# A change to a kernel

A Trainium2 kernel in Tile. Each change is traced through the code before it is run; then its result is given, and at the end why.

## The inputs

From the reference program:

~~~python
D_MODEL = 2048
BATCH = 1
SEQ = 512
DEPTH = 1
CHUNK = 64
N_META = 16
Q_BLOCK = 128
EPS = 1e-6
NEG_BIG = -1e30
MLA_HEADS = 8
Q_LORA = 512
KV_LORA = 512
NOPE_DIM = 128
ROPE_DIM = 64
V_DIM = 128
ROPE_THETA = 10000.0
SB_HEADS = 8
SB_HEAD_DIM = 128
A_WIDTH = MLA_HEADS * V_DIM
B_WIDTH = SB_HEADS * SB_HEAD_DIM
IN_SPLITS = (Q_LORA, KV_LORA, ROPE_DIM, B_WIDTH, B_WIDTH, B_WIDTH, D_MODEL, D_MODEL)
IN_COLS = sum(IN_SPLITS)
PEER_HEADS = 8
PEER_NKEYS = 128
PEER_N_EXPERTS = PEER_NKEYS * PEER_NKEYS
PEER_TOPK = 16
PEER_QDIM = 256
PEER_HALF = PEER_QDIM // 2
PEER_BLOCK = 128
kernel_name = "hybrid_mla_stickbreaking_peer_block"
_drawn_inputs = setup_inputs
def setup_inputs(seed: int = 0) -> dict:
    key = jax.random.key(seed)
    ks = jax.random.split(key, 20)
    f32 = jnp.float32
    def nrm(k, shape, scale):
        return jax.random.normal(k, shape, f32) * scale
    def gain(k, shape):
        return 1.0 + 0.05 * jax.random.normal(k, shape, f32)
    offsets = jax.random.randint(ks[1], (BATCH, 1), 0, 64) * CHUNK
    positions = (offsets + jnp.arange(SEQ, dtype=jnp.int32)[None, :]).astype(jnp.int32)
    return {
        "x": nrm(ks[0], (BATCH, SEQ, D_MODEL), 1.0),
        "positions": positions,
        "meta_tokens": nrm(ks[2], (N_META, D_MODEL), 1.0),
        "norm_mix_g": gain(ks[3], (DEPTH, D_MODEL)),
        "w_in": nrm(ks[4], (DEPTH, D_MODEL, IN_COLS), D_MODEL ** -0.5),
        "mla_q_norm_g": gain(ks[5], (DEPTH, Q_LORA)),
        "mla_w_uq": nrm(ks[6], (DEPTH, Q_LORA, MLA_HEADS * (NOPE_DIM + ROPE_DIM)), Q_LORA ** -0.5),
        "mla_kv_norm_g": gain(ks[7], (DEPTH, KV_LORA)),
        "mla_w_uk": nrm(ks[8], (DEPTH, KV_LORA, MLA_HEADS * NOPE_DIM), KV_LORA ** -0.5),
        "mla_w_uv": nrm(ks[9], (DEPTH, KV_LORA, MLA_HEADS * V_DIM), KV_LORA ** -0.5),
        "w_branch_a": nrm(ks[10], (DEPTH, A_WIDTH, D_MODEL), A_WIDTH ** -0.5),
        "w_branch_b": nrm(ks[11], (DEPTH, B_WIDTH, D_MODEL), B_WIDTH ** -0.5),
        "w_out": nrm(ks[12], (DEPTH, D_MODEL, D_MODEL), D_MODEL ** -0.5),
        "norm_ffn_g": gain(ks[13], (DEPTH, D_MODEL)),
        "peer_w_q": nrm(ks[14], (DEPTH, D_MODEL, PEER_HEADS * PEER_QDIM), D_MODEL ** -0.5),
        "peer_sub_keys": nrm(ks[15], (DEPTH, PEER_HEADS, 2, PEER_NKEYS, PEER_HALF), PEER_HALF ** -0.5),
        "peer_u": nrm(ks[16], (DEPTH, PEER_N_EXPERTS, D_MODEL), D_MODEL ** -0.5),
        "peer_v": nrm(ks[17], (DEPTH, PEER_N_EXPERTS, D_MODEL), 0.2),
        "final_norm_g": gain(ks[18], (D_MODEL,)),
    }
def setup_inputs(seed=0):
    import zlib
    import numpy as np
    out = dict(_drawn_inputs(seed))
    spreads = {}
    factors = {'mla_q_norm_g': 8.0, 'mla_kv_norm_g': 7.213, 'norm_ffn_g': 8.0}
    for name, (base, spread) in spreads.items():
        noise = np.random.default_rng([zlib.crc32(name.encode()), seed]).standard_normal(out[name].shape)
        drawn = base * np.exp(spread * noise) if base else spread * noise
        out[name] = __import__('jax').numpy.asarray(drawn.astype(out[name].dtype))
    for name, factor in factors.items():
        out[name] = (out[name] * factor).astype(out[name].dtype)
    return out
~~~

## The kernel

This version passes the check below. Parts that the changes do not touch are left out, as marked.

~~~python
import math
from contextlib import ExitStack
import numpy as np
import concourse.bass as bass
import concourse.tile as tile
from concourse import mybir
F32 = mybir.dt.float32
F32R = mybir.dt.float32r
BF16 = mybir.dt.bfloat16
I32 = mybir.dt.int32
U32 = mybir.dt.uint32
AF = mybir.ActivationFunctionType
ALU = mybir.AluOpType
AX = mybir.AxisListType
PSUM = bass.MemoryType.PSUM
DRAM = bass.MemoryType.DRAM
NOSYNC = mybir.DependencyInfo(mybir.DependencyClass.NoSync, mybir.DependencyReason.DATA)
SYNC = mybir.DependencyInfo(mybir.DependencyClass.Sync, mybir.DependencyReason.DATA)
P = 128
D = 2048
KC = D // P
SEQ = 512
META = 16
LEN = SEQ + META
EPS = 1e-6
NEG = -1e30
H = 8
QL = 512
ROPE = 64
NK = 128
NE = NK * NK
TOPK = 16
TA = SEQ - P
NB = 42
RB = P // NB
PB, KB = NB * RB, -(-P // RB)
ND = TA - NB
NT = 3
GRP = 4
TB = 32
NBT = -(-ND // TB)
QM, QS = 3, 5
NG = NK // GRP
STAY = (6, 7)
STEPS = [[(g, q) for q in ((0, 1, 2) if i % 2 == 0 else (3, 4, 5)) for g in (i - 1, i) if 0 <= g < NG] +
         [(i, q) for q in STAY if i < NG] for i in range(NG + 1)]
BLOCKS = [b for step in STEPS for b in step]
assert len(set(BLOCKS)) == len(BLOCKS) == 8 * NG
IN_SPLITS = (512, 512, 64, 1024, 1024, 1024, D, D)
OFFS = np.cumsum((0,) + IN_SPLITS)
CONST = {}
MIXER_CONST = ("tri", "perm", "neg", "qlo", "negrow", "freq", "sign", "halfpi")
def _constants():
    p = np.arange(P)
    cols = {
        "ident": np.eye(P),
        "ones": np.ones((P, P)),
        "tri": (p[:, None] >= p[None, :]),
        "perm": (p[:, None] == (p[None, :] ^ 32)),
        "neg": np.where(p[None, :] <= p[:, None], NEG, 0.0),
        "qlo": np.where(p[None, :] < 64, 1.0, 0.0) * np.ones((P, 1)),
        "negrow": np.full((P, 64), NEG),
        "freq": (10000.0 ** (-((p % 32) / 32.0)))[:, None],
        "sign": np.where(p % 64 < 32, -1.0, 1.0)[:, None],
        "iota": np.arange(TOPK)[None, :] * np.ones((P, 1)),
        "sel": (p[:, None] // RB == np.arange(NB)[None, :]),
        "eps": np.full((P, 1), EPS),
        "halfpi": np.full((P, 1), math.pi / 2),
    }
    out = []
    for part in range(2):
        arrs, o = [], 0
        for k, v in cols.items():
            if (k in MIXER_CONST) == bool(part):
# ... lines 75 to 77 left out
                arrs.append(v)
        out.append(np.ascontiguousarray(np.concatenate(arrs, axis=1)))
    return out
CONST_ARR = _constants()
GAINS = {"mix": (0, 16), "q": (16, 20), "kv": (20, 24), "ffn": (24, 40), "fin": (40, 56)}
FRONT = []
# ... lines 84 to 104 left out
FIDX = {n: i for i, n in enumerate(FRONT)}
def _layout(x, positions, meta_tokens, norm_mix_g, w_in, mla_q_norm_g, mla_w_uq, mla_kv_norm_g,
# ... lines 107 to 112 left out
    def blk(w):
        n = w.shape[0] // P
        return np.ascontiguousarray(w.reshape(n, P, P).transpose(1, 0, 2)).reshape(P, n * P)
    def half(w, hf):
        return blk(w[hf * 1024:(hf + 1) * 1024])
    def tile_of(name, m, hf):
# ... lines 119 to 123 left out
        if name == "kr":
            w = w_in[:, OFFS[2]:OFFS[3]]
            return half(np.concatenate([w, w], axis=1), hf)
        if name in ("uq", "uqr", "uk"):
            if name == "uk":
# ... lines 129 to 131 left out
            else:
                w = [np.concatenate([w_uq[:, hh * 192 + P:(hh + 1) * 192]
                                     for hh in (4 * m + 2 * j, 4 * m + 2 * j + 1)], axis=1)
                     for j in range(2)]
            return np.concatenate([blk(a) for a in w], axis=1)
        if name == "uv":
            w = w_uv[:, m * 512:(m + 1) * 512].reshape(2, 2, P, 512)[hf]
# ... lines 139 to 151 left out
    front = np.empty((len(FRONT), P, 1024), np.float32)
    for i, n in enumerate(FRONT):
        front[i] = tile_of(*n)
    ut = u.reshape(NK, NK, 2, 8, P).transpose(0, 2, 4, 3, 1).reshape(NK * 2, P, 1024)
    vb = v.reshape(NG, GRP, P, 8, 256).transpose(0, 3, 2, 1, 4).reshape(NG, 8, P, 1024)
    vb = np.stack([vb[b] for b in BLOCKS])
    xt = np.concatenate([f(meta_tokens), f(x)[0]], axis=0).T.reshape(KC, P, LEN)
    pos = np.concatenate([np.arange(META, dtype=np.int32), f(positions)[0].astype(np.int32)])
    gains = np.concatenate([f(g).reshape(-1, P).T for g in
                            (norm_mix_g, mla_q_norm_g, mla_kv_norm_g, norm_ffn_g, final_norm_g)], axis=1)
    c = np.ascontiguousarray
    return {"front": front, "ut": c(ut), "vb": c(vb), "u": c(u), "v": c(v), "xt": c(xt),
            "pos": c(pos[None]), "gains": c(gains), "const": CONST_ARR[0], "const_m": CONST_ARR[1],
            "iota": c(np.broadcast_to(np.arange(P, dtype=np.float32), (P, P)))}
def _two_pi_pieces(scale):
    out, rest = [], 2.0 * math.pi * scale
    for _ in range(4):
        e = math.frexp(rest)[1]
        q = math.ldexp(math.floor(math.ldexp(rest, 11 - e)), e - 11)
        out.append(q)
        rest -= q
    return out
def body(tc, nc, a, dbg=None):
    V, S, T, G, SP = nc.vector, nc.scalar, nc.tensor, nc.gpsimd, nc.sync
    top = ExitStack()
    cp = top.enter_context(tc.tile_pool(name="const", bufs=1, side="left"))
    wp = top.enter_context(tc.tile_pool(name="weights", bufs=3, side="left"))
    pp = top.enter_context(tc.tile_pool(name="psum", bufs=8, space=PSUM))
    dp = top.enter_context(tc.tile_pool(name="dram", bufs=1, space=DRAM))
    def ps_tile(name="ps"):
        return pp.tile([P, 512], F32, name=name, tag="ps")
    more = {"n": 0, "pool": None, "of": (4, (1,))}
    def raw_half():
        return wp.tile([P, 1024], F32, name="wr", tag="wr", bufs=4)
    def wtile(src, eng=None, parts=False):
        more["n"] += 1
        extra = more["pool"] is not None and more["n"] % more["of"][0] in more["of"][1]
        w_ = more["pool"] if extra else wp
        raw = raw_half()
        hi = w_.tile([P, 1024], F32R, name="wh", tag="wh")
        lo = w_.tile([P, 1024], F32R, name="wl", tag="wl")
        def load(s):
            SP.dma_start(raw[:, s], src[:, s])
            more["last"] = S.activation(hi[:, s], raw[:, s], AF.Copy)
            more["lo"] = (eng or V).tensor_sub(lo[:, s], raw[:, s], hi[:, s].bitcast(F32))
# ... lines 197 to 200 left out
    def front(name, m=0, hf=0, eng=None, parts=False):
        return wtile(a["front"][FIDX[(name, m, hf)]], eng, parts)
    def mm3(ps, wh, wl, xh, xl, start, stop):
        T.matmul(ps, wl, xh, start=start, stop=False)
        T.matmul(ps, wh, xl, start=False, stop=False)
        T.matmul(ps, wh, xh, start=False, stop=stop)
    def split(hi, lo, src, eng=None):
        S.activation(hi, src, AF.Copy)
        (eng or V).tensor_sub(lo, src, hi.bitcast(F32))
    def dump(name, ap):
        if dbg is not None and name in dbg:
            SP.dma_start(dbg[name], ap)
    def ln_exp(after=None):
        ins = S.preload_act_table_set("natural_log_exp_and_others")
        if after is not None:
            tc.add_manual_dep(ins.ins, after.ins.name, NOSYNC, reason="after the last function of another set")
    ln_exp()
    gn = cp.tile([P, 56], F32, name="gn")
    SP.dma_start(gn, a["gains"])
    csts = [cp.tile([P, CONST_ARR[0].shape[1]], F32, name="cst")]
    def C(k):
        return csts[CONST[k][0]][:, CONST[k][1]:CONST[k][2]]
    def gain(k):
        return gn[:, GAINS[k][0]:GAINS[k][1]]
    ident, ones = C("ident"), C("ones")
    gates = dp.tile([2, KC, P, SEQ], F32, name="gates")
    ht_d = dp.tile([KC, P, SEQ], F32, name="ht_d")
    gwb_d = dp.tile([NB, RB * KB], F32, name="gwb_d")
    eob_d = dp.tile([NB, RB * KB], I32, name="eob_d")
    h_d = dp.tile([NG, P, GRP, ND], F32, name="h_d")
    g_d = dp.tile([NG, P, NBT, GRP, TB], F32, name="g_d")
    def rstd(out, ssq, n, dim, pool, tags=("rs_v", "rs_r", "rs_t"), bufs=None):
        w = n // (2 if n > 512 else 1)
        for c0 in range(0, n, w):
            ps = ps_tile()
            T.matmul(ps[:, :w], ones, ssq[:, c0:c0 + w], start=True, stop=True)
            v = pool.tile([P, 512], F32, name="rs_v", tag=tags[0], bufs=bufs)
            r0 = pool.tile([P, 512], F32, name="rs_r", tag=tags[1], bufs=bufs)
            t = pool.tile([P, 512], F32, name="rs_t", tag=tags[2], bufs=bufs)
            v, r0, t = v[:, :w], r0[:, :w], t[:, :w]
            S.activation(t, ps[:, :w], AF.Ln, scale=1.0 / dim, bias=C("eps"))
            V.tensor_scalar(v, ps[:, :w], 1.0 / dim, EPS, ALU.mult, ALU.add)
            S.activation(r0, t, AF.Exp, scale=-0.5)
            V.tensor_mul(t, r0, r0)
            V.tensor_mul(t, t, v)
            V.tensor_scalar(t, t, -0.5, 1.5, ALU.mult, ALU.add)
            V.tensor_mul(out[:, c0:c0 + w], r0, t)
    mixer = ExitStack()
    mp = mixer.enter_context(tc.tile_pool(name="mixer", bufs=1, side="left"))
    csts.append(mp.tile([P, CONST_ARR[1].shape[1]], F32, name="cst_m"))
    tri_r = mp.tile([P, P], F32R, name="tri_r")
    ones_r = mp.tile([P, P], F32R, name="ones_r")
    bf = mp.tile([P, 3 * P + 64], BF16, name="bf")
    ident_b, neg_b, qlo_b, negrow_b = bf[:, :P], bf[:, P:2 * P], bf[:1, 2 * P:3 * P], bf[:1, 3 * P:]
    cos_t = mp.tile([P, LEN], F32, name="cos_t")
    sin_t = mp.tile([P, LEN], F32, name="sin_t")
    cqs = mp.tile([P, 4, SEQ], F32, name="cqs")
    ckvs = mp.tile([P, 4, LEN], F32, name="ckvs")
    krs = mp.tile([P, LEN], F32, name="krs")
    yb = mp.tile([P, H, SEQ], F32, name="yb")
    stage = ExitStack()
    xp = stage.enter_context(tc.tile_pool(name="x", bufs=1, side="right"))
    xh = xp.tile([P, KC, LEN], F32R, name="xh")
    xl = xp.tile([P, KC, LEN], F32R, name="xl")
    rx = xp.tile([P, LEN], F32, name="rx")
    ssx = xp.tile([P, LEN], F32, name="ssx")
    QC = [(META, SEQ)]
    KCOLS = [(0, 264), (264, 264)]
    def proj(name, m, cols):
        pss = [ps_tile() for _ in cols]
        for hf in range(2):
            wh, wl = front(name, m, hf)
            for k in range(8):
                kk = hf * 8 + k
                s = slice(k * P, (k + 1) * P)
                for ps, (c0, n) in zip(pss, cols):
                    mm3(ps[:, :n], wh[:, s], wl[:, s], xh[:, kk, c0:c0 + n], xl[:, kk, c0:c0 + n],
                        kk == 0, kk == KC - 1)
        return pss
    first = [ps_tile(), ps_tile()]
    with tc.tile_pool(name="load", bufs=3, side="right") as lp:
        def load_x(c):
            raw = lp.tile([P, LEN], F32, name="raw", bufs=KC)
            SP.dma_start(raw, a["xt"][c])
            more["xh"] = S.activation(xh[:, c], raw, AF.Copy, scale=gain("mix")[:, c:c + 1])
            more["xl"] = V.scalar_tensor_tensor(xl[:, c], raw, gain("mix")[:, c:c + 1], xh[:, c].bitcast(F32),
                                   ALU.mult, ALU.subtract)
            raws.append(raw)
        raws = []
        for hf in range(2):
# ... lines 291 to 299 left out
            for k in range(8):
                s, kk = slice(k * P, (k + 1) * P), 8 * hf + k
                for ps, (wh, wl, _) in zip(first, ws):
                    mm3(ps, wh[:, s], wl[:, s], xh[:, kk, META:], xl[:, kk, META:], kk == 0, kk == KC - 1)
        third = proj("cq", 2, QC)
        for c, raw in enumerate(raws):
            sq = S.activation(ssx if c == 0 else raw, raw, AF.Square)
            tc.add_manual_dep(sq.ins, more["xh"].ins.name, NOSYNC, reason="after the parts")
            if c:
                add = V.tensor_add(ssx, ssx, raw)
                tc.add_manual_dep(add.ins, more["xl"].ins.name, NOSYNC, reason="after the parts")
    SP.dma_start(csts[0], a["const"])
    SP.dma_start(csts[1], a["const_m"])
    V.tensor_copy(tri_r, C("tri"))
    V.tensor_copy(ones_r, ones)
    V.tensor_copy(bf[:, :P], ident)
    V.tensor_copy(bf[:, P:2 * P], C("neg"))
    V.tensor_copy(bf[:, 2 * P:3 * P], C("qlo"))
    V.tensor_copy(bf[:, 3 * P:], C("negrow"))
    ap_ = stage.enter_context(tc.tile_pool(name="sba", bufs=1, side="right"))
    def evac(dst, pss, cols):
        for ps, (c0, n) in zip(pss, cols):
            o = c0 - cols[0][0]
            ins = V.tensor_mul(dst[:, o:o + n], ps[:, :n], rx[:, c0:c0 + n])
        return ins
    def lora_sum(raw, n, tag):
        ssq = ap_.tile([P, LEN], F32, name="lssq", tag=tag, bufs=1)[:, :n]
        for m in range(4):
            if m == 0:
                G.tensor_mul(ssq, raw[:, m], raw[:, m])
            else:
                sq = ap_.tile([P, LEN], F32, name="lsq", tag="ex", bufs=1)[:, :n]
                G.tensor_mul(sq, raw[:, m], raw[:, m])
                G.tensor_add(ssq, ssq, sq)
        return ssq
    def lora_norm(raw, ssq, n, gk):
        r = ap_.tile([P, LEN], F32, name="lr", tag="ex", bufs=1)[:, :n]
        rstd(r, ssq, n, QL, ap_, ("spl", "vh", "vl"))
        for m in range(4):
            V.scalar_tensor_tensor(raw[:, m], raw[:, m], gain(gk)[:, m:m + 1], r, ALU.mult, ALU.mult)
    pss = [first[:1], first[1:], third, proj("cq", 3, QC)]
    rstd(rx, ssx, LEN, D, ap_, ("spl", "vh", "vl"))
    for m in range(4):
# ... lines 343 to 348 left out
    SO = (0, 512, 912, 1184, 1328, 1344)
    SN = (512, 400, 272, 144, 16)
    SJ = (0, 112, 240, 368, 496)
    SG = ((0, (0,)), (512, (1,)), (912, (2, 3, 4)))
    kh = ap_.tile([P, 640], F32R, name="kh")
    kl = ap_.tile([P, 640], F32R, name="kl")
    vr = ap_.tile([P, 640], F32, name="vr")
# ... lines 356 to 360 left out
    def sb_q(h):
        qh = ap_.tile([P, SEQ], F32R, name="qh", bufs=2)
        ql = ap_.tile([P, SEQ], F32R, name="ql", bufs=2)
        qraw = vr[:, :SEQ]
        evac(qraw, proj("sq", h, QC), QC)
        split(qh, ql, qraw)
        qhl[h] = (qh, ql)
    def sb_k(h):
        kraw = ap_.tile([P, 1344], F32, name="kraw", tag="ex")[:, :LEN]
        evac(kraw, proj("sk", h, KCOLS), KCOLS)
        split(kh[:, :LEN], kl[:, :LEN], kraw)
    def sb_v(h):
        evac(vr, proj("sv", h, KCOLS), KCOLS)
    def sb_vt(h):
        vh = ap_.tile([P, 5, P], F32R, name="vh")
        vl = ap_.tile([P, 5, P], F32R, name="vl")
        for t0, n in ((0, 4), (4, 1)):
            ps = ps_tile()
            for j in range(n):
                T.transpose(ps[:, j * P:(j + 1) * P], vr[:, (t0 + j) * P:(t0 + j + 1) * P], ident)
            o = ps[:, :n * P].rearrange("p (j d) -> p j d", d=P)
            split(vh[:, t0:t0 + n], vl[:, t0:t0 + n], o)
        vhl[h] = (vh, vl)
    def sb_z(h):
        qh, ql = qhl.pop(h)
        zs = ap_.tile([P, 1344], F32, name="zs")
        ex = ap_.tile([P, 1344], F32, name="ex")
        sph = ap_.tile([P, 1344], F32R, name="sph")
        spl = ap_.tile([P, 1344], F32R, name="spl")
        for g0, tl in SG:
# ... lines 391 to 400 left out
            S.activation(zs[:, g0:g0 + gl], ps[:, :gl], AF.Copy, scale=sb_scale)
        V.scalar_tensor_tensor(ex, zs, -1.0, zs, ALU.mult, ALU.min)
        S.activation(ex, ex, AF.Exp)
        S.activation(ex, ex, AF.Ln, bias=ones[:, :1])
# ... lines 405 to 409 left out
        rsh = ap_.tile([P, 832], F32R, name="rsh")
        rsl = ap_.tile([P, 832], F32R, name="rsl")
# ... lines 412 to 414 left out
    def sb_c(h):
# ... lines 416 to 432 left out
        ah = ap_.tile([P, 1344], F32R, name="ah", tag="sph")
        al = ap_.tile([P, 1344], F32R, name="al", tag="spl")
        split(ah, al, zs)
        sp_hl[h] = (ah, al)
    def sb_av(h):
        ah, al = sp_hl.pop(h)
        vh, vl = vhl.pop(h)
        ps = ps_tile()
        for t in range(5):
            e = slice(SO[t], SO[t + 1])
            T.matmul(ps[:, SJ[t]:], vl[:, t], ah[:, e], start=(t == 0), stop=False)
            T.matmul(ps[:, SJ[t]:], vh[:, t], al[:, e], start=False, stop=False)
            if t:
                T.matmul(ps[:, SJ[t]:], vh[:, t], ah[:, e], start=False, stop=False)
        T.matmul(ps, vh[:, 0], ah[:, :512], start=False, stop=True)
        S.activation(yb[:, h], ps, AF.Copy)
    gate_todo = [(m, gi) for m in range(KC) for gi in range(2)]
    def gate(n):
        for _ in range(n):
            m, gi = gate_todo.pop(0)
            gt = ap_.tile([P, SEQ], F32, name="gt", bufs=2)
            ev = evac(gt, proj(("ga", "gb")[gi], m, QC), QC)
            S.dma_start(gates[gi, m], gt)
    def rotary():
        pi_ = ap_.tile([P, LEN], I32, name="pi_", tag="zs", bufs=1)
        ang = ap_.tile([P, LEN], F32, name="ang", tag="ex", bufs=1)
        k1 = ap_.tile([P, LEN], F32, name="k1", tag="sph", bufs=1)
        k0 = ap_.tile([P, LEN], F32, name="k0", tag="spl", bufs=1)
        SP.dma_start(pi_, a["pos"][0].partition_broadcast(P))
        V.tensor_copy(ang, pi_)
        V.tensor_scalar(ang[:, META:], ang[:, META:], float(META), None, ALU.add)
        V.tensor_scalar(ang, ang, C("freq"), None, ALU.mult)
        magic = 12582912.0
        big, small = _two_pi_pieces(2048.0), _two_pi_pieces(1.0)
        V.tensor_scalar(k1, ang, 1.0 / (2.0 * math.pi * 2048.0), magic, ALU.mult, ALU.add)
        V.tensor_scalar(k1, k1, -magic, None, ALU.add)
        V.scalar_tensor_tensor(ang, k1, -big[0], ang, ALU.mult, ALU.add)
        V.scalar_tensor_tensor(k0, k1, -big[1], ang, ALU.mult, ALU.add)
        V.tensor_scalar(k0, k0, 1.0 / (2.0 * math.pi), magic, ALU.mult, ALU.add)
        V.tensor_scalar(k0, k0, -magic, None, ALU.add)
        V.scalar_tensor_tensor(ang, k0, -small[0], ang, ALU.mult, ALU.add)
        for kk, piece in ((k1, big[1]), (k0, small[1]), (k1, big[2]), (k0, small[2]), (k1, big[3]), (k0, small[3])):
            V.scalar_tensor_tensor(ang, kk, -piece, ang, ALU.mult, ALU.add)
        V.tensor_scalar(ang, ang, math.pi - 1e-6, -(math.pi - 1e-6), ALU.min, ALU.max)
        S.activation(sin_t, ang, AF.Sin)
        V.tensor_scalar(sin_t, sin_t, C("sign"), None, ALU.mult)
        V.tensor_scalar(k0, ang, -1.0, None, ALU.mult)
        V.tensor_tensor(k0, k0, ang, ALU.max)
        ln_exp(S.activation(cos_t, k0, AF.Sin, scale=-1.0, bias=C("halfpi")))
# ... lines 482 to 511 left out
    yp = yap.enter_context(tc.tile_pool(name="ya", bufs=1, side="right", reuse_waits="tile"))
    ya = yp.tile([P, H, SEQ], F32, name="ya")
    stage = ExitStack()
    lp = stage.enter_context(tc.tile_pool(name="mla", bufs=1, side="right", reuse_waits="tile"))
    cqh = lp.tile([P, 4, SEQ], F32R, name="cqh")
    cql = lp.tile([P, 4, SEQ], F32R, name="cql")
    ckh = lp.tile([P, 4, LEN], F32R, name="ckh")
    ckl = lp.tile([P, 4, LEN], F32R, name="ckl")
    krh = lp.tile([P, LEN], F32R, name="krh")
    krl = lp.tile([P, LEN], F32R, name="krl")
# ... lines 522 to 524 left out
    def rope(dh, dl, raw, cols):
        for c0, n in cols:
            o = c0 - cols[0][0]
            ps = ps_tile()
            T.matmul(ps[:, :n], C("perm"), raw[:, o:o + n], start=True, stop=True)
            t1 = lp.tile([P, SEQ], F32, name="t1", bufs=1)[:, :n]
            t2 = lp.tile([P, SEQ], F32, name="t2", bufs=1)[:, :n]
            G.tensor_mul(t1, raw[:, o:o + n], cos_t[:, c0:c0 + n])
            V.tensor_mul(t2, ps[:, :n], sin_t[:, c0:c0 + n])
            V.tensor_add(t1, t1, t2)
            split(dh[:, o:o + n], dl[:, o:o + n], t1)
    def values(hf):
        vnh = lp.tile([P, 5, 512], F32R, name="vnh")
        vnl = lp.tile([P, 5, 512], F32R, name="vnl")
# ... lines 539 to 551 left out
    def lora(w, j, xh_, xl_, cols):
        wh, wl = w
        pss = [ps_tile() for _ in cols]
        for k in range(4):
            s = slice(j * 512 + k * P, j * 512 + (k + 1) * P)
            for ps, (c0, n) in zip(pss, cols):
                mm3(ps[:, :n], wh[:, s], wl[:, s], xh_[:, k, c0:c0 + n], xl_[:, k, c0:c0 + n], k == 0, k == 3)
        return pss
    vn, qk, pts = {}, {}, {}
    PO = (0, 144, 416, 816, 1344)
    def mla_r(hf):
        w = front("uqr", hf)
        for j in range(2):
            (ps,) = lora(w, j, cqh, cql, [(0, SEQ)])
            raw = lp.tile([P, SEQ], F32, name="qrr", bufs=2)
            S.activation(raw, ps, AF.Copy)
            qr[2 * hf + j] = raw
    def mla_rope(hp):
        rh = lp.tile([P, SEQ], F32R, name="rh", bufs=2)
        rl = lp.tile([P, SEQ], F32R, name="rl", bufs=2)
        rope(rh, rl, qr[hp], QC)
        qr[hp] = (rh, rl)
    def mla_p(h):
# ... lines 575 to 577 left out
        qnh = lp.tile([P, SEQ], F32R, name="qnh", bufs=2)
        qnl = lp.tile([P, SEQ], F32R, name="qnl", bufs=2)
        knh = lp.tile([P, LEN], F32R, name="knh", bufs=2)
        knl = lp.tile([P, LEN], F32R, name="knl", bufs=2)
        (ps,) = lora(qk["w"][0], hj, cqh, cql, [(0, SEQ)])
        split(qnh, qnl, ps)
        yield
        for ps, (c0, n) in zip(lora(qk["w"][1], hj, ckh, ckl, KCOLS), KCOLS):
            split(knh[:, c0:c0 + n], knl[:, c0:c0 + n], ps[:, :n])
        qk[h] = (qnh, qnl, knh, knl)
        yield
    def mla_s(h):
        qnh, qnl, knh, knl = qk.pop(h)
        rh, rl = qr[h // 2]
        rs = slice(h % 2 * ROPE, (h % 2 + 1) * ROPE)
        pt = lp.tile([P, PO[4]], F32, name="pt", bufs=2)
        for i in range(4):
# ... lines 595 to 597 left out
            mx = lp.tile([P, 2], F32, name="mx", bufs=2)
            sm = lp.tile([P, 2], F32, name="sm", bufs=2)
            nb = lp.tile([P, 1], F32, name="nb", bufs=2)
            pss = []
            for pi, (c0, n) in enumerate(parts):
                ps = ps_tile()
                ks = slice(c0, c0 + n)
# ... lines 605 to 607 left out
                mm3(ps[:, :n], rh[rs, qs], rl[rs, qs], krh[rs, ks], krl[rs, ks], False, True)
                V.reduce_max(mx[:, pi:pi + 1], ps[:, :n], axis=AX.X)
                pss.append(ps)
            if len(parts) > 1:
                V.tensor_tensor(mx[:, :1], mx[:, :1], mx[:, 1:], ALU.max)
            V.tensor_scalar(nb, mx[:, :1], -at_scale, None, ALU.mult)
            o = PO[i]
            for pi, (c0, n) in enumerate(parts):
                S.activation(pt[:, o + c0:o + c0 + n], pss[pi][:, :n], AF.Exp, bias=nb, scale=at_scale,
                             accum_out=sm[:, pi:pi + 1])
            if len(parts) > 1:
                V.tensor_add(sm[:, :1], sm[:, :1], sm[:, 1:])
            V.reciprocal(sm[:, :1], sm[:, :1])
            V.tensor_scalar(pt[:, o:o + nk], pt[:, o:o + nk], sm[:, :1], None, ALU.mult)
            if i == 3:
                pts[h] = pt
            yield
    def mla_y(h):
        pt = pts.pop(h)
        hs = slice(h % 4 * P, (h % 4 + 1) * P)
        py = ps_tile()
        pend = None
        for b in (0, 4, 1, 2, 3, None):
            new = None
            if b is not None:
# ... lines 633 to 637 left out
                th = lp.tile([P, SEQ], F32R, name="th", bufs=2)
                tl_ = lp.tile([P, SEQ], F32R, name="tl_", bufs=2)
                split(th[:r, :n], tl_[:r, :n], ps[:r, :n])
                new = (b, i0, r, n, th, tl_)
            yield
            if pend is not None:
                b, i0, r, n, th, tl_ = pend
# ... lines 645 to 650 left out
    def run(*gens):
        gens = list(gens)
        while gens:
            for g in list(gens):
                if next(g, gens) is gens:
                    gens.remove(g)
# ... lines 657 to 676 left out
    sp2 = stage.enter_context(tc.tile_pool(name="branch", bufs=1, side="right"))
    ys = []
    for n, y in (("a", ya), ("b", yb)):
        yh_ = sp2.tile([P, H, SEQ], F32R, name=f"yh_{n}")
        yl_ = sp2.tile([P, H, SEQ], F32R, name=f"yl_{n}")
# ... lines 682 to 686 left out
    bp = merge.enter_context(tc.tile_pool(name="merge", bufs=1, side="left"))
    mgh = bp.tile([P, KC, SEQ], F32R, name="mgh")
    mgl = bp.tile([P, KC, SEQ], F32R, name="mgl")
    for m in range(KC):
        acc = []
        for name, yh_, yl_, gi in (("wa", *ys[0], 0), ("wb", *ys[1], 1)):
            gt = sp2.tile([P, SEQ], F32, name="g2", bufs=4)
# ... lines 694 to 707 left out
    xp_ = top.enter_context(tc.tile_pool(name="natural", bufs=1, side="right"))
    xg = xp_.tile([P, D], F32, name="xg")
    xgb = xp_.tile([P, D], F32, name="xgb")
    hgp = hgs.enter_context(tc.tile_pool(name="hg", bufs=1, side="right"))
    hgh = hgp.tile([P, KC, SEQ], F32R, name="hgh")
    hgl = hgp.tile([P, KC, SEQ], F32R, name="hgl")
    rh_ = hgp.tile([P, SEQ], F32, name="rh_")
    gr_last = hgp.tile([P, 2, P], F32, name="gr_last")
    rcol = hgp.tile([P, 1], F32, name="rcol")
    rcolb = hgp.tile([P, 1], F32, name="rcolb")
    with tc.tile_pool(name="outp", bufs=2, side="right") as op:
        late = []
        def natural(m, gr):
            pt_ = ps_tile()
            for j, (x_, w) in enumerate(((xg, P), (xgb, PB))):
                T.transpose(pt_[:w, j * P:(j + 1) * P], gr[:, j, :w], ident)
                S.activation(x_[:w, m * P:(m + 1) * P], pt_[:w, j * P:(j + 1) * P], AF.Copy)
        for m in range(KC):
            xr = op.tile([P, SEQ], F32, name="xr", bufs=3)
# ... lines 727 to 737 left out
            if m == KC - 1:
                sq = op.tile([P, SEQ], F32, name="hsq")
                S.activation(sq, xr, AF.Square)
                V.tensor_add(rh_, rh_, sq)
            S.activation(hgh[:, m], xr, AF.Copy, scale=gm)
            V.scalar_tensor_tensor(hgl[:, m], xr, gm, hgh[:, m].bitcast(F32), ALU.mult, ALU.subtract)
            if m < KC - 1:
                sq = rh_ if m == 0 else op.tile([P, SEQ], F32, name="hsq")
# ... lines 746 to 748 left out
            gr = op.tile([P, 2, P], F32, name="gr") if m < KC - 1 else gr_last
            V.tensor_scalar(gr[:, 0], xr[:, TA:], gm, None, ALU.mult)
            V.tensor_scalar(gr[:, 1, :PB].rearrange("p (t r) -> p t r", r=RB),
                            xr[:, ND:TA, None].to_broadcast([P, NB, RB]), gm, None, ALU.mult)
            late.append((m, gr))
            if m:
# ... lines 755 to 760 left out
    rp = rt.enter_context(tc.tile_pool(name="routes", bufs=1, side="left"))
    act = rp.tile([P, P], F32, name="act")
    gw_all = rp.tile([P, 4, P], F32, name="gw_all")
    eo = rp.tile([P, P], I32, name="eo")
    actb = rp.tile([P, KB], F32, name="actb")
    gwb = rp.tile([P, KB], F32, name="gwb")
    eob = rp.tile([P, KB], I32, name="eob")
    stage = ExitStack()
    rk = stage.enter_context(tc.tile_pool(name="rank", bufs=1, side="right"))
    v1 = rk.tile([P, 4, 16, TOPK], F32, name="v1")
    i1 = rk.tile([P, 4, 16, TOPK], U32, name="i1")
    def top16(vals, idx, src, n):
        wk = rk.tile([P, n], F32, name="wk", tag=f"wk{n}")
        V.max(vals[:, :8], src)
        V.max_index(idx[:, :8], vals[:, :8], src)
        V.match_replace(wk, vals[:, :8], src, -3.0e38)
        V.max(vals[:, 8:], wk)
        V.max_index(idx[:, 8:], vals[:, 8:], wk)
    iota = C("iota")
    sh2 = [P, H, TOPK]
    er = rk.tile([P, P], I32, name="er")
    keys = {}
    def spread_rows():
        b0 = ND - (NT - 1) * P
        nil = rk.tile([NB, RB * KB - P], F32, name="nil")
        V.memset(nil, 0.0)
        V.memset(eob.bitcast(F32), 0.0)
        SP.dma_start(eob_d[:, P:], nil.bitcast(I32))
        SP.dma_start(gwb_d[:, P:], nil)
        SP.dma_start(eob_d[:, :P], er[b0:])
        SP.dma_start(gwb_d[:, :P], gw_all[b0:, NT - 1])
        SP.dma_start(eob[:PB], eob_d.rearrange("t (r k) -> (t r) k", r=RB))
        SP.dma_start(gwb[:PB], gwb_d.rearrange("t (r k) -> (t r) k", r=RB))
    def route(ti, n, pool):
        shp = [P, n, TOPK, TOPK]
        tv = pool.tile([P, H, TOPK], F32, name="tv", bufs=1)
        ef = keys[ti] = pool.tile([P, 2, H, TOPK], F32, name="ef", bufs=1)
        for h0 in range(0, H, n):
            hs = slice(2 * h0, 2 * (h0 + n))
            vv, ii = (t[:, ti, hs].rearrange("p (h c) k -> p h c k", c=2) for t in (v1, i1))
            i1f = pool.tile([P, n, 2, TOPK], F32, name="i1f", bufs=1)
            V.tensor_copy(i1f, ii)
            cand = pool.tile([P, n, TOPK, TOPK], F32, name="cand", bufs=1)
            V.tensor_tensor(cand, vv[:, :, 0, :, None].to_broadcast(shp), vv[:, :, 1, None, :].to_broadcast(shp), ALU.add)
            yield
            tp = pool.tile([P, n, TOPK], U32, name="tp", bufs=1)
            for h in range(n):
                top16(tv[:, h0 + h], tp[:, h], cand[:, h].rearrange("p a b -> p (a b)"), 256)
                yield
            for c, (op_, arg) in enumerate(((ALU.logical_shift_right, 4), (ALU.bitwise_and, 15))):
                pu = pool.tile([P, n, TOPK], U32, name="pu", bufs=1)
                pf = pool.tile([P, n, TOPK], F32, name="pf", bufs=1)
                V.tensor_scalar(pu, tp, arg, None, op_)
                V.tensor_copy(pf, pu)
                oh = pool.tile([P, n, TOPK, TOPK], F32, name="oh", tag="cand", bufs=1)
                V.tensor_tensor(oh, pf[:, :, :, None].to_broadcast(shp), iota[:, None, None, :].to_broadcast(shp), ALU.is_equal)
                yield
                V.tensor_tensor(oh, oh, i1f[:, :, c, None, :].to_broadcast(shp), ALU.mult)
                yield
                V.reduce_sum(ef[:, c, h0:h0 + n], oh, axis=AX.X)
                yield
        e_ = pool.tile([P, H, TOPK], F32, name="e_", bufs=1)
        V.scalar_tensor_tensor(e_, ef[:, 0], float(NK), ef[:, 1], ALU.mult, ALU.add)
        ev = e_.rearrange("p h k -> p (h k)")
        if ti == 3:
            V.tensor_copy(eo, ev)
        gw = gw_all[:, ti].rearrange("p (h k) -> p h k", k=TOPK)
        V.tensor_tensor(gw, tv, tv[:, :, :1].to_broadcast(sh2), ALU.subtract)
        S.activation(gw, gw, AF.Exp)
        sm = pool.tile([P, H], F32, name="gsum", bufs=1)
        V.reduce_sum(sm, gw, axis=AX.X)
        V.reciprocal(sm, sm)
        V.tensor_tensor(gw, gw, sm[:, :, None].to_broadcast(sh2), ALU.mult)
        if ti == NT - 1:
            V.tensor_copy(er, ev)
    early = route(3, 2, rk)
    with tc.tile_pool(name="score", bufs=2, side="left") as sp_, \
            tc.tile_pool(name="normed", bufs=8, side="right") as xn:
        raws = []
        def raw_in():
            t = xn.tile([P, ND], F32, name="xn")
            G.dma_start(t, ht_d[len(raws)][:, :ND])
            raws.append(t)
        sk = {}
        def scores(hc, qh, ql):
            ps = ps_tile()
            skh, skl = sk["now"]
            s = slice(hc % 8 * P, (hc % 8 + 1) * P)
            for ti in range(4):
                t = slice(ti * P, (ti + 1) * P)
                mm3(ps[:, t], qh[:, t], ql[:, t], skh[:, s], skl[:, s], True, True)
            sc = sp_.tile([P, 4, NK], F32, name="sc")
            S.activation(sc, ps.rearrange("p (t n) -> p t n", n=NK), AF.Copy)
            for ti in (3, 2, 0, 1):
                top16(v1[:, ti, hc], i1[:, ti, hc], sc[:, ti], NK)
            if hc % 4 == 3:
                for _ in range(9):
                    next(early, None)
        late = []
        wq = {(0, hf): front("wq", 0, hf, G if hf else V) for hf in range(2)}
        for _ in range(8):
            raw_in()
        for hc in range(16):
# ... lines 864 to 872 left out
            qh = sp_.tile([P, SEQ], F32R, name="pqh")
            ql = sp_.tile([P, SEQ], F32R, name="pql")
            qf = sp_.tile([P, SEQ], F32, name="qf")
            if hc == 0:
                for hf in range(2):
                    wq[1, hf] = front("wq", 1, hf)
                for m in range(KC):
                    V.scalar_tensor_tensor(raws[m], raws[m], gain("ffn")[:, m:m + 1], rh_[:, :ND], ALU.mult, ALU.mult)
                    split(hgh[:, m, :ND], hgl[:, m, :ND], raws[m])
                    if len(raws) < KC:
# ... lines 883 to 889 left out
            if hc == 1:
                pt_ = ps_tile()
                rr = sp_.tile([P, 4, NK], F32, name="sc")[:, 0]
                V.tensor_copy(rr[:, :PB].rearrange("p (t r) -> p t r", r=RB), rh_[:, ND:TA, None].to_broadcast([P, NB, RB]))
                T.transpose(pt_[:, :P], rh_[:, TA:], ident)
                T.transpose(pt_[:PB, P:2 * P], rr[:, :PB], ident)
# ... lines 896 to 899 left out
            if hc % 8 == 0:
                wr_ = raw_half()
                skh = sp_.tile([P, 1024], F32R, name="skh", bufs=1)
                skl = sp_.tile([P, 1024], F32R, name="skl", bufs=1)
# ... lines 904 to 907 left out
    vi = rt.enter_context(tc.tile_pool(name="vi", bufs=2, side="left"))
    def hin_tile():
        return vi.tile([P, D], F32, name="hin", tag="hin")[:, :GRP * ND].rearrange("p (j t) -> p j t", t=ND)
    rw = rt.enter_context(tc.tile_pool(name="rows", bufs=2, side="left"))
    up = stage.enter_context(tc.tile_pool(name="up", bufs=2, side="left"))
    gb = {}
    iota_f = raw_half()[:, :P]
    SP.dma_start(iota_f, a["iota"])
    iota_b = gr_last[:, 0].bitcast(BF16).rearrange("p (k t) -> p k t", t=2)
    S.activation(iota_b, iota_f[:, :, None].to_broadcast([P, P, 2]), AF.Copy)
    keys_b = gr_last[:, 1].bitcast(BF16).rearrange("p (c t) -> p c t", c=2)
    more_oh = up.tile([P, 2, P, 2], BF16, name="more_oh", bufs=1)
    ohs = list(rh_.bitcast(BF16).rearrange("p (i c k t) -> p i c k t", i=2, c=2, t=2)[:, i] for i in range(2)) + [more_oh]
    wos = up.tile([P, 2, 2, P, 2], BF16, name="wos", bufs=1)
    last = up.tile([P, 3, P, 2], BF16, name="last", bufs=1)
    last_b = up.tile([P, P], BF16, name="last_b", bufs=1)
    wt = up.tile([P, 2, P], F32, name="wt", bufs=1)
    def after_gelu(ins):
        if "gelu" in more:
            tc.add_manual_dep(ins.ins, more["gelu"].ins.name, NOSYNC, reason="not before its block")
    def gates_of(ti):
        ef = keys[ti]
        ps = ps_tile()
        for j, src in enumerate((ef[:, 0].rearrange("p h k -> p (h k)"), ef[:, 1].rearrange("p h k -> p (h k)"),
                                 gw_all[:, ti])):
            T.transpose(ps[:, j * P:(j + 1) * P], src, ident)
        S.activation(keys_b, ps[:, :2 * P].rearrange("p (c t) -> p c t", c=2), AF.Copy)
# ... lines 935 to 940 left out
        V.tensor_sub(last_b, rest, wt[:, 1])
        yield
        n = min(P, ND - ti * P)
        bank = None
        for p in range(n // 2 + 2):
# ... lines 946 to 951 left out
            if p < n // 2:
                V.tensor_tensor(ohs[p % 3], keys_b[:, :, None, t0:t0 + 2].to_broadcast([P, 2, P, 2]),
                                iota_b[:, None].to_broadcast([P, 2, P, 2]), ALU.is_equal)
                V.tensor_tensor(last[:, p % 3], ohs[p % 3][:, 0], last_b[:, None, t0:t0 + 2].to_broadcast([P, P, 2]), ALU.mult)
            yield
            gate_out()
            if p > 1:
                if p % 2 == 0:
                    bank = ps_tile()
                for t in range(2):
                    o = ((p - 2) % 2 * 2 + t) * P
                    for c, x in enumerate((last[:, (p - 2) % 3, :, t], wos[:, p % 2, 1, :, t], wos[:, p % 2, 0, :, t])):
                        T.matmul(bank[:, o:o + P], ohs[(p - 2) % 3][:, 1, :, t], x, start=c == 0, stop=c == 2)
                if p % 2 or p == n // 2 + 1:
                    p0 = (p - 2) // 2 * 4
                    banks.append((bank, ti * P + p0, min(4, n - p0)))
    banks = []
    gs = {"sent": 0, "done": 0, "pool": None, "gated": False, "six": None}
    def gate_out(hold=3):
        for _ in range(min(2, len(banks))):
# ... lines 972 to 975 left out
            if o == 0:
                gb["now"] = [vi.tile([P, NK // 2, TB], F32, name="gb", tag="gin") for _ in range(2)]
                if ND - tok < TB:
                    for half in gb["now"]:
                        G.memset(half[:, :, ND - tok:], 0.0)
            for hf, half in enumerate(gb["now"]):
                after_gelu(S.activation(half[:, :, o:o + w].rearrange("p i t -> p t i"),
                                        ps.rearrange("p (t f i) -> p f t i", t=4, f=2)[:, hf, :w], AF.Copy))
# ... lines 984 to 988 left out
    routed = []
    def routing():
        for ti in (2, 0, 1):
            yield from route(ti, 2, rk)
            routed.append(ti)
            while routed:
                yield
    def gating():
        for _ in range(NT):
            while not routed:
                yield
            g_ = gates_of(routed[0])
            next(g_)
            routed.pop()
            yield
            yield from g_
        while banks:
            gate_out(1)
            yield
        gs["gated"] = True
    for _ in early:
        pass
    steps, gate_steps = routing(), gating()
    NR = P + KB
    todo = [("u", k) for k in range(NR)] + [("v", k) for k in range(NR)]
    NU = NR + 4
    PACE = (2, 14, 60, 124, NK - 0.5), (0, 10, 72, 169.5, NU)
    PACE_V = (0, 64, 484), (0, 17, 2 * NR - NU)
    OWN = 166
    yv, yvb = xg, xgb
    rows = {}
    def send():
# ... lines 1021 to 1028 left out
        if tag != "rows":
            row = vi.tile([P, D], F32, name="row", tag=tag)
        elif gs["pool"] is not None and n % 3 == 0:
            row = gs["pool"].tile([P, D], F32, name="row", bufs=1)
        else:
            row = rw.tile([P, D], F32, name="row")
        idx = eo[:, k:k + 1] if k < P else eob[:, k - P:k - P + 1]
        G.indirect_dma_start(out=row, out_offset=None, in_=a[src],
                             in_offset=bass.IndirectOffsetOnAxis(ap=idx, axis=0))
        rows[n] = row
        gs["sent"] += 1
    def row_step(mark, lead):
# ... lines 1041 to 1046 left out
        if src == "u":
            ins = V.scalar_tensor_tensor(row, row, 1.0, x, ALU.mult, ALU.mult, accum_out=w)
        elif k in (0, P):
            ins = V.tensor_scalar(y, row, w, None, ALU.mult)
        else:
            ins = V.scalar_tensor_tensor(y, row, w, y, ALU.mult, ALU.add)
        tc.add_manual_dep(ins.ins, mark.ins.name, NOSYNC, reason="keeps the gathers spread")
        gs["done"] += 1
# ... lines 1055 to 1060 left out
    def group_g(g):
        gt = vi.tile([P, D], F32, name="gin", tag="gin")[:, :NBT * GRP * TB]
        gt = gt.rearrange("p (b j t) -> p b j t", j=GRP, t=TB)
        SP.dma_start(gt, g_d[g])
        return gt
    held = {}
    def group_in(g):
        if g not in held:
            ht = hin_tile()
            SP.dma_start(ht, h_d[g])
            held[g] = [ht, group_g(g)]
    def gated(h, g):
        o = ND // TB * TB
        q = h[:, :, :o].rearrange("p j (b t) -> p b j t", t=TB)
        V.tensor_mul(q, q, g[:, :ND // TB])
        if o < ND:
            V.tensor_mul(h[:, :, o:], h[:, :, o:], g[:, NBT - 1, :, :ND - o])
    def rows_due(pos):
        while gs["done"] < np.interp(pos, PACE[0], PACE[1]):
            n = gs["done"]
            row_step(more["lo"], 6 if gs["six"] is not None and gs["six"] + 4 <= n < OWN - 6 else 4 if n < OWN - 4 else 2)
    more["pool"] = stage.enter_context(tc.tile_pool(name="weights_u", bufs=1, side="left"))
    for e in range(NK):
# ... lines 1084 to 1102 left out
        hb = up.tile([P, ND], F32, name="hb")
        more["gelu"] = S.activation(hb, ps[:, :ND], AF.Gelu)
        S.dma_start(h_d[g][:, e % GRP], hb)
        if e == NK - 2:
            gated(*held[0])
            parts = {0: [vi.tile([P, D], F32R, name=x, tag=t)[:, :GRP * ND].rearrange("p (j t) -> p j t", t=ND)
# ... lines 1109 to 1113 left out
    assert gs["done"] == NU
    more["pool"] = None
    stage.close()
    hgs.close()
    fin = ExitStack()
    ap2 = fin.enter_context(tc.tile_pool(name="acc", bufs=1, side="right", reuse_waits="tile"))
    vp = fin.enter_context(tc.tile_pool(name="vp", bufs=2, side="left", reuse_waits="tile"))
    more["of"] = 4, (0,)
    more["pool"] = fin.enter_context(tc.tile_pool(name="weights_v", bufs=1, side="left", reuse_waits="tile"))
    acc = ap2.tile([P, KC, SEQ], F32, name="acc")
    def group_split(g):
        parts[g] = [vp.tile([P, GRP, ND], F32R, name=x, bufs=3) for x in ("vah", "val")]
        split(*parts[g], held.pop(g)[0])
    n = 0
    gs["pool"] = vp
    ssf = ap2.tile([P, SEQ], F32, name="ssf")
    rf = ap2.tile([P, SEQ], F32, name="rf")
    def fin_add(c, t0, t1, first):
        t = slice(t0, t1)
        sq = ssf if first else vp.tile([P, SEQ], F32, name="fsq", bufs=1)
        S.activation(sq[:, t], acc[:, c, t], AF.Square)
        if not first:
            V.tensor_add(ssf[:, t], ssf[:, t], sq[:, t])
    def fin_out(t0, t1):
        rstd(rf[:, t0:t1], ssf[:, t0:t1], t1 - t0, D, vp, bufs=1)
        for c0, n in ((0, 1), (1, 2), (3, 3), (6, 3), (9, 3), (12, 2), (14, 1), (15, 1)):
            for c in range(c0, c0 + n):
                V.scalar_tensor_tensor(acc[:, c, t0:t1], acc[:, c, t0:t1], gain("fin")[:, c:c + 1],
                                       rf[:, t0:t1], ALU.mult, ALU.mult)
            SP.dma_start(a["out"][c0:c0 + n, :, t0:t1].rearrange("k p t -> p k t"), acc[:, c0:c0 + n, t0:t1])
    banks_of, begun, done = {}, {STAY[0] * 2 + c for c in range(4)} | set(range(6, 12)), []
    def residual(c, dst, t):
        ld = S.dma_start(dst, ht_d[c][:, t])
        tc.add_manual_dep(ld.ins, more["last"].ins.name, NOSYNC, reason="keeps the loads spread")
    RES = {2: 6, 3: 7, 4: 8, 5: 9, 7: 10, 8: 11}
    at = 0
    for i, step in enumerate(STEPS):
# ... lines 1151 to 1167 left out
        for qi, (g, q8) in enumerate(step):
# ... lines 1169 to 1174 left out
            if qi == 0 and 3 <= i < 9:
                hres = vp.tile([P, ND], F32, name="hres", bufs=1)
# ... lines 1177 to 1186 left out
            for dc in range(2):
                c = q8 * 2 + dc
                goes_on = c in banks_of
                stays = g < NG - 1 and (q8 in STAY or (g + 1, q8) in step)
                ps = banks_of.pop(c) if goes_on else ps_tile()
                ah, al = parts[g]
# ... lines 1193 to 1199 left out
                elif c not in begun:
                    begun.add(c)
                    mark = V.tensor_copy(acc[:, c, :ND], ps[:, :ND])
                else:
# ... lines 1204 to 1217 left out
def kernel(**inputs):
    import concourse.bacc as bacc
    from concourse.bass_utils import run_bass_kernel_spmd
    arrays = _layout(**inputs)
    nc = bacc.Bacc("TRN2", target_bir_lowering=False, num_devices=1)
    aps = {k: nc.dram_tensor(k, v.shape, mybir.dt.from_np(v.dtype), kind="ExternalInput").ap()
           for k, v in arrays.items()}
    aps["out"] = nc.dram_tensor("out", (KC, P, SEQ), F32, kind="ExternalOutput").ap()
# ... lines 1226 to 1231 left out
~~~

## The check

Each version is built for the chip and then run in the instruction-level simulator with its race detector on. The run must end, and the outputs must be finite and agree with the reference within bounds. A version can fail by a data race, a semaphore race, a deadlock, NaN or inf, wrong values, a read of memory that it has not written, or a refusal by the build. The simulator fills memory that was never written with NaN and refuses most reads of bytes that still belong to an earlier tile. Tile gives a tile its slot at its first write; tiles of one tag take their slots in the order in which the code first writes them, while other ready work may be reordered; a deadlock over slots is found when the kernel is built.

## Change 1, to the kernel above

~~~diff
--- before.py
+++ after.py
@@ -63,6 +63,7 @@
         "freq": (10000.0 ** (-((p % 32) / 32.0)))[:, None],
         "sign": np.where(p % 64 < 32, -1.0, 1.0)[:, None],
         "iota": np.arange(TOPK)[None, :] * np.ones((P, 1)),
+        "first": np.where(np.arange(TOPK) < 4, 16 * np.arange(TOPK), 48 + 4 * np.arange(TOPK))[None, :] * np.ones((P, 1)),
         "sel": (p[:, None] // RB == np.arange(NB)[None, :]),
         "eps": np.full((P, 1), EPS),
         "halfpi": np.full((P, 1), math.pi / 2),
@@ -792,7 +793,7 @@
         SP.dma_start(eob[:PB], eob_d.rearrange("t (r k) -> (t r) k", r=RB))
         SP.dma_start(gwb[:PB], gwb_d.rearrange("t (r k) -> (t r) k", r=RB))
     def route(ti, n, pool):
-        shp = [P, n, TOPK, TOPK]
+        shp = [P, 2, TOPK, TOPK]
         tv = pool.tile([P, H, TOPK], F32, name="tv", bufs=1)
         ef = keys[ti] = pool.tile([P, 2, H, TOPK], F32, name="ef", bufs=1)
         for h0 in range(0, H, n):
@@ -800,25 +801,39 @@
             vv, ii = (t[:, ti, hs].rearrange("p (h c) k -> p h c k", c=2) for t in (v1, i1))
             i1f = pool.tile([P, n, 2, TOPK], F32, name="i1f", bufs=1)
             V.tensor_copy(i1f, ii)
-            cand = pool.tile([P, n, TOPK, TOPK], F32, name="cand", bufs=1)
-            V.tensor_tensor(cand, vv[:, :, 0, :, None].to_broadcast(shp), vv[:, :, 1, None, :].to_broadcast(shp), ALU.add)
+            cand = pool.tile([P, 512], F32, name="cand", bufs=1)[:, :n * 112].rearrange("p (h x) -> p h x", x=112)
+            for x0, a0, na, nb in ((0, 0, 4, 16), (64, 4, 12, 4)):
+                V.tensor_tensor(cand[:, :, x0:x0 + na * nb].rearrange("p h (a b) -> p h a b", b=nb),
+                                vv[:, :, 0, a0:a0 + na, None].to_broadcast([P, n, na, nb]),
+                                vv[:, :, 1, None, :nb].to_broadcast([P, n, na, nb]), ALU.add)
+            step = pool.tile([P, n, TOPK], F32, name="step", bufs=1)
+            V.tensor_copy(step[:, :, :1], i1f[:, :, 0, :1])
+            V.tensor_sub(step[:, :, 1:], i1f[:, :, 0, 1:], i1f[:, :, 0, :TOPK - 1])
             yield
             tp = pool.tile([P, n, TOPK], U32, name="tp", bufs=1)
             for h in range(n):
-                top16(tv[:, h0 + h], tp[:, h], cand[:, h].rearrange("p a b -> p (a b)"), 256)
+                top16(tv[:, h0 + h], tp[:, h], cand[:, h], 112)
                 yield
-            for c, (op_, arg) in enumerate(((ALU.logical_shift_right, 4), (ALU.bitwise_and, 15))):
-                pu = pool.tile([P, n, TOPK], U32, name="pu", bufs=1)
-                pf = pool.tile([P, n, TOPK], F32, name="pf", bufs=1)
-                V.tensor_scalar(pu, tp, arg, None, op_)
-                V.tensor_copy(pf, pu)
-                oh = pool.tile([P, n, TOPK, TOPK], F32, name="oh", tag="cand", bufs=1)
-                V.tensor_tensor(oh, pf[:, :, :, None].to_broadcast(shp), iota[:, None, None, :].to_broadcast(shp), ALU.is_equal)
-                yield
-                V.tensor_tensor(oh, oh, i1f[:, :, c, None, :].to_broadcast(shp), ALU.mult)
-                yield
-                V.reduce_sum(ef[:, c, h0:h0 + n], oh, axis=AX.X)
-                yield
+            pu = pool.tile([P, n, TOPK], U32, name="pu", bufs=1)
+            pf, pb, p12 = (pool.tile([P, n, TOPK], F32, name=x, bufs=1) for x in ("pf", "pb", "p12"))
+            V.tensor_copy(pf, tp)
+            V.tensor_scalar(pu, tp, 15, None, ALU.bitwise_and)
+            V.tensor_copy(pb, pu)
+            V.tensor_scalar(pu, tp, 12, None, ALU.bitwise_and)
+            V.tensor_copy(p12, pu)
+            V.scalar_tensor_tensor(p12, pf, 64.0, p12, ALU.is_ge, ALU.mult)
+            V.tensor_sub(pb, pb, p12)
+            yield
+            for c, (place, table, op_) in enumerate(((pf, C("first"), ALU.is_ge), (pb, iota, ALU.is_equal))):
+                for h in range(0, n, 2):
+                    oh = pool.tile([P, 512], F32, name="oh", tag="cand", bufs=1).rearrange("p (h k a) -> p h k a", h=2, k=TOPK)
+                    key = step[:, h:h + 2] if c == 0 else i1f[:, h:h + 2, 1]
+                    V.tensor_tensor(oh, place[:, h:h + 2, :, None].to_broadcast(shp), table[:, None, None, :].to_broadcast(shp), op_)
+                    yield
+                    V.tensor_tensor(oh, oh, key[:, :, None, :].to_broadcast(shp), ALU.mult)
+                    yield
+                    V.reduce_sum(ef[:, c, h0 + h:h0 + h + 2], oh, axis=AX.X)
+                    yield
         e_ = pool.tile([P, H, TOPK], F32, name="e_", bufs=1)
         V.scalar_tensor_tensor(e_, ef[:, 0], float(NK), ef[:, 1], ALU.mult, ALU.add)
         ev = e_.rearrange("p h k -> p (h k)")
@@ -833,7 +848,7 @@
         V.tensor_tensor(gw, gw, sm[:, :, None].to_broadcast(sh2), ALU.mult)
         if ti == NT - 1:
             V.tensor_copy(er, ev)
-    early = route(3, 2, rk)
+    early = route(3, 4, rk)
     with tc.tile_pool(name="score", bufs=2, side="left") as sp_, \
             tc.tile_pool(name="normed", bufs=8, side="right") as xn:
         raws = []
@@ -989,7 +1004,7 @@
     routed = []
     def routing():
         for ti in (2, 0, 1):
-            yield from route(ti, 2, rk)
+            yield from route(ti, 4, rk)
             routed.append(ti)
             while routed:
                 yield
~~~

### Trace

1. Hunks in order.
 - `_constants` gains `"first"`, 16 columns, so `cst` and `a["const"]` widen by 64 bytes per partition.
 - `route`: `shp` has a fixed 2 in place of `n`.
 - `route`: `cand` is a `[P, 512]` tile viewed as `[P, n, 112]`, filled by two adds. `step` is new.
 - `top16` runs over 112 values, so its scratch tag becomes `wk112` instead of `wk256`.
 - Decoding uses `pu`, `pf`, `pb`, `p12`, then a loop over two tables and pairs of heads with `oh` on tag `cand`.
 - `early = route(3, 4, rk)` and `yield from route(ti, 4, rk)`: `n` goes from 2 to 4. No semaphore or PSUM bank is named.

2. Constant. "first" is not in `MIXER_CONST`, so it belongs to part 0 and `csts[0]`, loaded by `SP.dma_start(csts[0], a["const"])`. The lines that fill `CONST` are partly left out, but the loop is generic over `cols`. The values are 0, 16, 32, 48, then 48+4a: 64 at a=4, 68 at a=5, 108 at a=15. The load precedes `route` in the code, so the table is written before its first read.

3. Candidate set: does 112 lose a winner? Both lists are sorted downwards, so (a, b) has at least (a+1)(b+1)-1 pairs at or above it, and a top-16 pair can be chosen with (a+1)(b+1) ≤ 16. Rows 0..3 keep all 16 columns (64 values). Row 4 needs b ≤ 2 and later rows less, and four columns are kept (48 values). No winner is lost, and the a-major order is kept.

4. Decoding by hand.
 - Place 37: `first` ≤ 37 holds for a=0,1,2, so the sum telescopes to i1[2]; 37&15 = 5 and `p12` is multiplied by 0, giving b=5.
 - Place 64: a=0..4 count, giving i1[4]; 64&15 = 0, b=0.
 - Place 111: all 16 count, giving i1[15]; 15-12 = 3, b=3.
 The differences are small integers, exact in fp32. `scalar_tensor_tensor(p12, pf, 64.0, p12, is_ge, mult)` writes each element where it reads it. The arithmetic holds.

5. Shapes and operands. For n=4 the view takes 4*112 = 448 of 512 columns. The adds write 0..63 and 64..111 of each head, so every byte read by `top16` is written. The broadcasts have three free dimensions, as many as the former `[P, n, 16, 16]` ones. `oh` is 2*16*16 = 512, and `key` is `[P, 2, 16]` for both tables. All operands are SBUF on VectorE, which is legal. The masks run on U32 and are copied to F32 afterwards.

6. Tag `cand`, one buffer: one `cand` then four `oh` tiles per group of four heads. The last read of `cand` is in the fourth `top16`, before the first `oh` write; each `oh` ends in its `reduce_sum` before the next begins. No earlier tile of the tag is needed later, so no wait cycle forms.

7. Space in `rk`. Growth: `i1f` 256, `step` 256, `tp` 128, `pu` 128, `pf` 128, `pb` 256, `p12` 256, total 1408; `wk` falls by 576 and `cst` grows 64, net 896 bytes. The tightest point is the `u` loop.
 - Printed tiles on the left: `cst` and `gn` 1548, weights 40960, routes 3588, `vi` 32768, `rw` 16384, `up` 8624, `weights_u` 8192, total 112064.
 - Right: `xg`/`xgb` 16384, `hg` 68616, `rk` about 15844, total 100844.
 - 212908, against about 208 KiB. Rounding each tile to 32 bytes adds roughly 180 and could overrun.
 The Trainium skill's SBUF page gives the usable size only as about 208 KiB, and lines of `gates_of` are left out. A build refusal is possible here but not established.

8. Pacing of `early`. One group now yields 1+4+1+2*2*3 = 18 times, two groups 36. Formerly four groups of 1+2+6 = 9 gave 36. The calls in `scores` are `if hc % 4 == 3: for _ in range(9): next(early, None)`, at hc = 3, 7, 11, 15, again 36. The count agrees, but does the data arrive in time?

9. First trip, hc = 3. The old generator had n=2: `hs = slice(2 * h0, 2 * (h0 + n))` = 0..3, exactly the lists for hc 0..3, just written by `top16(v1[:, ti, hc], i1[:, ti, hc], ...)`. Now n=4 gives `hs` = 0..7. The first `next` runs `V.tensor_copy(i1f, ii)` over `i1[:, 3, 0:8]` and the adds over `v1[:, 3, 0:8]`. Only entries 0..3 for `ti` = 3 have been written.

10. Does anything else write entries 4..7 beforehand? `v1` and `i1` are allocated in `rk`, with no memset printed. Their writer in the printed code is `top16` in `scores`, called for one `hc` at a time. The loop `for hc in range(16)` has left-out lines, which may defer the call, but the advance of `early` sits inside `scores(hc)` itself, after that call's own `top16`. In ascending order the reads at hc=3 are issued before the writes for hc = 4..7. Tile orders a later write behind an earlier read, so it cannot bring those writes forward. The reads therefore fall on bytes never written in these tiles.

11. Remaining trips. In those nine calls the third and fourth `top16` also consume the unwritten heads 2 and 3. At hc=7 the first group ends. At hc=11, `hs` = 8..15 is read with only 8..11 written: the same fault again. In `routing()`, `ti` = 2, 0, 1 run after all 16 `scores`, so n=4 is sound there. Only tile 3 is fed too early.

12. Weighing. The selection and decoding are right. The early read of `i1[:, 3, 4:8]` and `v1[:, 3, 4:8]` follows from printed lines on every schedule and would stop the simulator, before wrong routes could reach an output. The tight space of step 7 could refuse the build sooner, but it rests on rounding and an approximate limit. The forecast is a read of memory never written.

Verdict before the run: it reads memory that it has not written, or goes out of bounds (chance of passing: 4 in 100).

### Result

The version was refused by the build.

~~~text
ValueError: Not enough space for pool "weights_u" with 8 kb per partition, max_allocated=0 in MemoryType.SB. There was 7.75 kb per partition left
  Pool allocated at kernel.py:1097
  line 1242, in kernel: body(tc, nc, aps)
  line 1232, in body: top.close()
~~~

## Trying a fix

Step 7 foresaw this refusal: `weights_u` wants 8 kb and 7.75 kb is left. `i1f` is dead before `e_` is written, so one shared 512-byte slot supplies the space. Step 9's early read, still hidden, needs `early` at two heads; `routing()` keeps four.

~~~diff
--- before.py
+++ after.py
@@ -800,5 +800,5 @@
             hs = slice(2 * h0, 2 * (h0 + n))
             vv, ii = (t[:, ti, hs].rearrange("p (h c) k -> p h c k", c=2) for t in (v1, i1))
-            i1f = pool.tile([P, n, 2, TOPK], F32, name="i1f", bufs=1)
+            i1f = pool.tile([P, n, 2, TOPK], F32, name="i1f", tag="e_", bufs=1)
             V.tensor_copy(i1f, ii)
             cand = pool.tile([P, 512], F32, name="cand", bufs=1)[:, :n * 112].rearrange("p (h x) -> p h x", x=112)
@@ -849,5 +849,5 @@
         if ti == NT - 1:
             V.tensor_copy(er, ev)
-    early = route(3, 4, rk)
+    early = route(3, 2, rk)
     with tc.tile_pool(name="score", bufs=2, side="left") as sp_, \
             tc.tile_pool(name="normed", bufs=8, side="right") as xn:
~~~

The shared slot frees 512 bytes against a shortage of about 256, and every `i1f` read precedes the `e_` write, so no slot cycle forms. With n=2, `early` has 40 yields: groups start at its calls 1, 11, 21 and 31, each after its lists are written, and `for _ in early` drains the last four. The remaining risk is a left-out line that counts on 36 yields or another tight pool. Chance of passing: 88 in 100.

The patched version passed the check.

The run confirms that the build now finds room for `weights_u` and that the check passes; the patched version was not run on a chip. Sharing the slot of `i1f` with `e_` cures the shortage. The line `early = route(3, 2, rk)` gives up the four-head groups for tile 3 only. No run tested it alone, so the early read rests on the code.

## Why change 1 failed

The rule, from the message, is that the pools open together must fit in SBUF. The `rank` pool is still open when `weights_u` is entered, and step 7's net growth of 896 bytes falls on that point. By the message's rounded figure the kernel before the change had about 640 bytes spare there, and that slack protected it.

The second fault has its own rule: a generator advanced inside `scores` may read only the lists that earlier calls and the current one have written. Before the change `n = 2` kept each group to the four lists just written.

On a chip. The build refuses this version, so no program exists and nothing reaches a chip.

The trace in hindsight. Step 12 went wrong. Step 7 had the right place and growth: its printed tiles sum to 212908, and rounding adds roughly 180, giving about 213088 against about 212,800. That is a few hundred bytes over. Step 12 set this aside because "it rests on rounding and an approximate limit", and ranked a simulator read first, although a build refusal comes before any simulation. Left-out lines could add bytes but not free the printed tiles. The refusal's shortage of about 256 bytes agrees with this.

The second fault, steps 9 to 11, recounts correctly, but no run reached it, so "would stop the simulator" is not shown. The patched version does not have it: each group of `early` reads four lists. Its 1+2+1+6 = 10 yields per group outnumber the nine calls of a visit, so the generator falls behind the lists and never runs ahead of them.

To carry over. When a change enlarges tiles in a pool that stays open beside nearly full SBUF, add up every open pool in padded bytes at the tightest point. A sum over the limit is a build refusal that precedes any run-time fault.
